# A change to a kernel

A Trainium2 kernel in raw Bass. Each change is traced through the code before it is run; then its result is given, and at the end why.

## The inputs

From the reference program:

~~~python
D_MODEL = 1024
BATCH = 1
SEQ = 512
DEPTH = 1
HEAD_DIM = 64
ATTN_HEADS = 8
ATTN_WIDTH = ATTN_HEADS * HEAD_DIM
ROPE_DIM = HEAD_DIM // 4
ROPE_THETA = 500000.0
DILATED_PATTERNS = ((128, 1), (512, 4), (2048, 16))
HG_HEADS = 4
HG_EXPAND = 128
HG_VDIM = 128
HG_KDIM = HG_HEADS * HG_EXPAND
HG_WIDTH = HG_HEADS * HG_VDIM
HG_CHUNK = 64
MIX_WIDTH = ATTN_WIDTH + HG_WIDTH
IN_SIZES = (ATTN_WIDTH, ATTN_WIDTH, ATTN_WIDTH, HG_KDIM, HG_KDIM, HG_WIDTH, HG_WIDTH)
IN_COLS = sum(IN_SIZES)
D_FF = 2816
EPS = 1e-6
NEG_INF = -1e30
DEPTH_2 = 2
N_HEADS = 8
N_KV = 2
HPG = N_HEADS // N_KV
ATTN_W = N_HEADS * HEAD_DIM
KV_W = N_KV * HEAD_DIM
CONV_CH = D_MODEL - ATTN_W
CONV_W = 3
D_MIX = ATTN_W + CONV_CH
CMP_BLOCK = 32
CMP_STRIDE = 16
CMP_HIDDEN = 256
SEL_BLOCK = 64
SEL_TOPN = 16
WINDOW = 512
WIN_QBLOCK = 128
SEL_QCHUNK = 64
N_EXPERTS = 8
TOP_K = 2
D_FF_EXPERT = 1408
N_DENSE = (DEPTH_2 + 1) // 2
N_MOE = DEPTH_2 // 2
ALPHA = (2 * DEPTH_2) ** 0.25
LN_EPS = 1e-5
def setup_inputs(seed=0):
    out = dict(first_inputs(seed))
    for name, value in second_inputs(seed + 1).items():
        if name != "x":
            out[name + "_2"] = value
    return out
def setup_inputs(seed=0):
    import zlib
    import numpy as np
    out = dict(_drawn_inputs(seed))
    spreads = {}
    factors = {'ffn1_norm': 3.188,
     'q_norm': 8.0,
     'k_norm': 8.0,
     'hg_out_norm': 4.497,
     'ffn2_norm': 5.525,
     'cmp_pos_2': 5.023,
     'cmp_b1_2': 8.0,
     'cmp_b2_2': 8.0}
    for name, (base, spread) in spreads.items():
        noise = np.random.default_rng([zlib.crc32(name.encode()), seed]).standard_normal(out[name].shape)
        drawn = base * np.exp(spread * noise) if base else spread * noise
        out[name] = jnp.asarray(drawn.astype(out[name].dtype))
    for name, factor in factors.items():
        out[name] = (out[name] * factor).astype(out[name].dtype)
    return out
~~~

## The kernel

This version passes the check below. Parts that the changes do not touch are left out, as marked.

~~~python
from contextlib import ExitStack
import numpy as np
import concourse.bass as bass
from concourse import mybir
F32 = mybir.dt.float32
F32R = mybir.dt.float32r
I32 = mybir.dt.int32
U32 = mybir.dt.uint32
ALU = mybir.AluOpType
ACT = mybir.ActivationFunctionType
AX = mybir.AxisListType
P = 128
# ... lines 13 to 15 left out
KD = D // P
# ... lines 17 to 51 left out
SLOT = 24 * TILE
ITEM = 16 * TILE
IDENT, ONES_D, ONES_H, ROT, HMASK, LESS_D = (P * i for i in range(6))
NCONST = 6 * P
# ... lines 56 to 67 left out
def stream_plan():
# ... lines 69 to 73 left out
        for part, n in enumerate(FF_PARTS):
            stage(f"{name}_up{part}", [ITEM] * n)
            stage(f"{name}_down{part}", [2 * n * TILE] * 4)
    ffn("ffn1")
# ... lines 78 to 93 left out
def build(nc, t, out):
    sizes, first = stream_plan()
    with ExitStack() as ctx:
# ... lines 97 to 100 left out
        consts = sb("consts", [P, NCONST])
        vecs = sb("vecs", [P, NVEC])
        stack1 = ExitStack()
        xT = sb("xT", [P, KD, S], on=stack1)
        xh = sb("xh", [P, KD, S], F32R, on=stack1)
        xl = sb("xl", [P, KD, S], F32R, on=stack1)
        raw = sb("raw", [P, 2, SLOT], on=stack1)
        wh = sb("wh", [P, 2, SLOT], F32R, on=stack1)
        wl = sb("wl", [P, 2, SLOT], F32R, on=stack1)
        rstd = sb("rstd", [P, S], on=stack1)
        with ExitStack() as ffn_scope:
            ah = sb("ah", [P, max(FF_PARTS), S], F32R, on=ffn_scope)
            al = sb("al", [P, max(FF_PARTS), S], F32R, on=ffn_scope)
            silu_t = sb("silu_t", [P, 2, S], on=ffn_scope)
# ... lines 115 to 169 left out
        with ExitStack() as moe:
# ... lines 171 to 190 left out
            mtab = sb("mtab", [P, sum(w for _, w in MTAB)], on=moe)
# ... lines 192 to 213 left out
        ps = ctx.enter_context(nc.psum_tensor("ps", [P, 8, S], F32))
        ident = consts[:, IDENT:IDENT + P]
# ... lines 216 to 218 left out
        raw_loaded = [sem("raw_loaded0"), sem("raw_loaded1")]
        hi_ready, lo_ready, item_done, evac_done = (sem(n) for n in ("hi_ready", "lo_ready", "item_done", "evac_done"))
        consts_loaded, vecs_loaded, stored = sem("consts_loaded"), sem("vecs_loaded"), sem("stored")
        x_loaded = [sem(f"x_loaded{i}") for i in range(KD)]
        raw_first, hi_first, lo_first = sem("raw_first"), sem("hi_first"), sem("lo_first")
# ... lines 224 to 227 left out
        act_chain, dve_chain = sem("act_chain"), sem("dve_chain")
        n_sum, n_sq, n_stat, n_rstd, n_out, n_mean, n_ctr, n_bias = (sem(n) for n in (
            "n_sum", "n_sq", "n_stat", "n_rstd", "n_out", "n_mean", "n_ctr", "n_bias"))
        RMS = {"ffn1": 0, "mix": 1, "ffn2": 2}
        RMS_GAIN = {"ffn1": "ffn1_norm", "mix": "mix_norm", "ffn2": "ffn2_norm"}
# ... lines 233 to 238 left out
        splits = ["ffn1", "mix", "mixed0", "ffn2", "ln_in", "mixed1", "ln1_0", "ln2_0", "mixed2", "tok"]
# ... lines 240 to 244 left out
        def by_part(ap, part):
            return ap.rearrange("p (m k c) -> p m k c", m=2, c=TILE)[:, :, 4 * part:4 * part + 4]
# ... lines 247 to 275 left out
        hk = raw[:, :, ITEM:ITEM + 2 * S]
# ... lines 277 to 288 left out
        def pe_block1_mixer(pe):
            nq, no = first["inq"], first["outh"]
            def stat(c):
# ... lines 292 to 294 left out
                nc.tensor.matmul(ps[:, 7], consts[:, ONES_H:ONES_H + P], rnq[:, c % 2], start=True, stop=True).then_inc(q_stat, 1)
# ... lines 296 to 330 left out
            def stat_h(h):
                pe.wait_ge(h_sq, h + 1)
                nc.tensor.matmul(ps[:, 4], consts[:, ONES_D:ONES_D + P], hn[:, 0], start=True, stop=True).then_inc(h_stat, 1)
            def dense(n, m, x):
                k, product = x // 3, x % 3
                tile = slice((m * KD + k) * TILE, (m * KD + k + 1) * TILE)
                w = wl if product == 2 else wh
                v = xl if product == 1 else xh
                return nc.tensor.matmul(ps[:, m], w[:, n % 2, tile], v[:, k], start=(x == 0), stop=(x == 23))
            def dense_tok(n, tt, i):
                k = (i + 4) % KD
                cols, tok = slice(k * 256, (k + 1) * 256), slice(tt * P, (tt + 1) * P)
                for product in range(3):
                    v = xl if product == 2 else xh
                    w = wl if product == 1 else wh
# ... lines 346 to 422 left out
            def dense_h(x):
# ... lines 424 to 433 left out
                mm = nc.tensor.matmul(ps[:, m], (wl if product == 2 else wh)[:, n % 2, tile], recurrent(wl if product == 1 else wh, k),
# ... lines 435 to 437 left out
            def dense_a(j, k):
# ... lines 439 to 443 left out
                for m in range(2):
                    tile = slice((m * 4 + k) * TILE, (m * 4 + k + 1) * TILE)
                    for product in range(3):
                        mm = nc.tensor.matmul(ps[:, 4 * (n % 2) + m], (wl if product == 2 else wh)[:, n % 2, tile],
# ... lines 448 to 530 left out
        def act_block1_mixer(act, chain):
# ... lines 532 to 544 left out
            def keys(h):
# ... lines 546 to 548 left out
                nc.scalar.copy(flat(ktok), ps[:, 3]).then_inc(h_ktok, 1)
# ... lines 550 to 560 left out
            def hi_h(h):
                act.wait_ge(h_rec, h + 1)
                nc.scalar.copy(recurrent(wh, h), hn[:, 2]).then_inc(h_hi, 1)
            def hold(c):
# ... lines 565 to 571 left out
                nc.scalar.copy(flat(xh[:, held(c)]), flat(pqk[:, 2 * c:2 * c + 2])).then_inc(qk_hi, 1)
# ... lines 573 to 597 left out
            def copy(s):
                c, i = unit1(s)
                if s >= 4:
                    act.wait_ge(b_pv, s // 2 - 1)
                for g in range(2):
                    act.wait_ge(b_turned, 2 * s + g + 1)
                    nc.scalar.copy(pt1[:, (s // 2) % 2, 0:i + 1, g, s % 2],
                                   ps[:, 4 + g, 0:(i + 1) * P].rearrange("p (j q) -> p j q", q=P)).then_inc(b_copied, 1)
            def out_hi(c):
                act.wait_ge(b_pv, 2 * c + 2)
                nc.scalar.copy(xh[:, c], ps[:, 6 + c % 2]).then_inc(x_hi, 1)
            for s in range(STEPS1 + 4):
                if s < STEPS1:
                    exp(s)
                if 0 <= s - 2 < STEPS1:
                    copy(s - 2)
# ... lines 614 to 623 left out
        def dve_block1_mixer(dve, chain):
            nq, no = first["inq"], first["outh"]
            hmask = consts[:, HMASK:HMASK + P].bitcast(I32)
# ... lines 627 to 664 left out
            def finish(h):
# ... lines 666 to 672 left out
                nc.vector.tensor_tensor(recurrent(wl, h), hn[:, 2], recurrent(wh, h).bitcast(F32), ALU.subtract).then_inc(h_lo, 1)
# ... lines 674 to 717 left out
            def add_half(q):
                n, m = no + q // 2, q % 2
                dve.wait_ge(item_done, n + 1) if m else dve.wait_ge(p_half, 6 + q // 2 + 1)
                nc.vector.tensor_tensor(xT[:, q], ps[:, m], xT[:, q], ALU.add).then_inc(evac_done if m else p_evac, 1)
# ... lines 722 to 752 left out
        cs = raw[:, 0, ITEM:ITEM + 2 * 16 * NPAD].rearrange("p (g i c n) -> p g i c n", g=2, i=NT, c=4)
        ptc = raw[:, 1, ITEM:ITEM + NT * 2 * P].rearrange("p (i g q) -> p i g q", i=NT, g=2)
# ... lines 755 to 765 left out
        def pe_mixer(pe, l, mixed_early):
            n0, nb = first[f"cmp{l + 1}"], first[f"conv{l + 1}"]
            u0, t0 = STEPS1 + STEPS * l, NT * l
            def conv(q, lo, hi):
                n, m, bank = nb + q // 2, q % 2, q % 2
                for x in range(lo, hi):
# ... lines 772 to 782 left out
                    w = wl if product == 2 else wh
# ... lines 784 to 787 left out
            for j in range(4):
# ... lines 789 to 795 left out
                for hh in range(2):
                    for c in range(8):
# ... lines 798 to 801 left out
                        nc.tensor.matmul(dst, wh[:, slot, cols], x2, start=(j % 2 == 0 and c == 0), stop=False)
# ... lines 803 to 891 left out
        def act_mixer(act, chain, l):
# ... lines 893 to 895 left out
            for j in range(4):
# ... lines 897 to 901 left out
                if j == 0:
                    for kv in range(2):
                        act.wait_ge(d_window, 2 * l + kv + 1)
                        nc.scalar.copy(windows(kv)[:, :, 0], wnf.rearrange("p c g n -> p c (g n)")).then_inc(d_hi, 1)
                else:
                    act.wait_ge(item_done, n + 1)
                    dst = qh[:, 2 * j - 2:2 * j] if j < 3 else kh[:]
                    nc.scalar.copy(flat(dst), flat(ps[:, in_bank(l + 1, j):in_bank(l + 1, j) + 2])).then_inc(q_hi, 1)
# ... lines 910 to 921 left out
            def conv_in(q):
                act.wait_ge(v_half, 6 * l + q // 2 + 1)
                nc.scalar.copy(cz[:, q // 2], ps[:, 0]).then_inc(v_u, 1)
            def half_split(n, h):
                act.wait_ge(raw_loaded[n % 2], (n // 2 + 1) * 16)
                act.wait_ge(item_done, n - 1)
                cols = slice(h * (ITEM // 2), (h + 1) * (ITEM // 2))
                ins = nc.scalar.copy(wh[:, n % 2, cols], raw[:, n % 2, cols])
                if h:
                    ins.then_inc(hi_ready, 1)
# ... lines 932 to 943 left out
            def copy(s):
                t, i, b, c = unit_of(s)
                if s >= 4:
                    act.wait_ge(b_pv, u0 // 2 + s // 2 - 1)
                for g in range(2):
                    act.wait_ge(b_turned, 2 * (u0 + s) + g + 1)
                    nc.scalar.copy(pt2[:, (s // 2) % 2, 0:i + 1, g, s % 2],
                                   ps[:, 4 + g, 0:(i + 1) * P].rearrange("p (j q) -> p j q", q=P)).then_inc(b_copied, 1)
            def copy_cmp(t):
                act.wait_ge(c_turned, t0 + t + 1)
                nc.scalar.copy(ptc[:, TILES[t]].rearrange("p g q -> p (g q)"), ps[:, 4, 0:2 * P]).then_inc(c_copied, 1)
            def out_hi(t):
                act.wait_ge(o_done, t0 + t + 1)
                i = TILES[t]
                nc.scalar.copy(qh[:, :, i * P:(i + 1) * P], ps[:, 6 + t % 2].rearrange("p (c q) -> p c q", c=4)).then_inc(o_hi, 1)
            for s in range(STEPS + 4):
                if s < STEPS:
                    exp(s)
                if 0 <= s - 2 < STEPS:
                    copy(s - 2)
# ... lines 964 to 977 left out
                for c in range(4):
                    if s == chunk_end(8 + c) + 2:
                        act.wait_ge(v_conv, 4 * l + c + 1)
                        nc.scalar.copy(conv_part(wh, c), cy[:, c]).then_inc(x_hi, 1)
        def dve_mixer(dve, chain, l):
# ... lines 983 to 986 left out
            for j in range(4):
# ... lines 988 to 993 left out
                if j == 0:
# ... lines 995 to 997 left out
                    for kv in range(2):
# ... lines 999 to 1014 left out
                        if kv:
                            dve.sem_inc(evac_done, 1)
# ... lines 1017 to 1030 left out
            for j in range(4):
# ... lines 1032 to 1034 left out
                if j % 2 == 0:
                    dve.sem_inc(evac_done, 1)
# ... lines 1037 to 1046 left out
                dve.sem_inc(d_hidden, 1)
            def half_split(n, h):
                dve.wait_ge(hi_ready, n + 1)
                cols = slice(h * (ITEM // 2), (h + 1) * (ITEM // 2))
                ins = nc.vector.tensor_tensor(wl[:, n % 2, cols], raw[:, n % 2, cols], wh[:, n % 2, cols].bitcast(F32), ALU.subtract)
# ... lines 1052 to 1065 left out
            def conv_out(q):
# ... lines 1067 to 1074 left out
                dve.sem_inc(v_conv, 1)
# ... lines 1076 to 1144 left out
            for s in range(STEPS + 4):
# ... lines 1146 to 1167 left out
                for c in range(4):
                    if s == chunk_end(8 + c) + 3:
                        dve.wait_ge(x_hi, base + c + 1)
                        nc.vector.tensor_tensor(conv_part(wl, c), cy[:, c], conv_part(wh, c).bitcast(F32), ALU.subtract).then_inc(x_lo, 1)
# ... lines 1172 to 1205 left out
        def sp_moe(sp):
            def load(expert, n):
                src = t["moe"][bass.ds(expert * NI + n, 1) if not isinstance(expert, int) else slice(expert * NI + n, expert * NI + n + 1)]
                sp.dma_start(raw_m[:, n % RAWS, 0:moe_size(n)],
                             src.rearrange("o p c -> (o p) c")[:, 0:moe_size(n)]).then_inc(e_raw[n % RAWS], 16)
            sp.wait_ge(evac_done, len(sizes))
            for n in range(RAWS):
                load(0, n)
            sp.dma_start(lastrow[:], t["lastrow"].to_broadcast([P, 2 * D])).then_inc(lastrow_loaded, 16)
            for tt in range(NT):
                sp.wait_ge(m_rows, 2 * tt + 2)
                sp.dma_start(rows_dram[tt * P:(tt + 1) * P], xtok[:, tt]).then_inc(rows_stored, 16)
            sp.wait_ge(y_zero, 1)
            sp.wait_ge(e_gather, 32)
            for part in range(2 * NT):
                sp.dma_start(y_dram[part * P:(part + 1) * P], yin[:, 0, 0]).then_inc(y_cleared, 16)
            for n in range(RAWS, NI):
                sp.wait_ge(e_done, n - RAWS + 1)
                load(0, n)
            sp.wait_ge(m_list, 1)
            passes = sp.value_load(plan[0:1, 0, NP_AT:NP_AT + 1], min_val=NE, max_val=NE + EXTRA)
            with sp.Fori(0, passes - 1) as q:
                expert = sp.value_load(plan[0:1, 1, bass.ds(q + 1, 1)], min_val=0, max_val=NE - 1)
                for n in range(NI):
                    sp.wait_ge(e_done, q * NI + (NI + n - RAWS + 1))
                    load(expert, n)
            for tt in range(NT):
                sp.wait_ge(f_row, tt + 1)
                sp.dma_start(out[tt * P:(tt + 1) * P], xtok[:, tt]).then_inc(stored, 16)
            sp.wait_ge(stored, 16 * NT)
        def pool_moe(pool):
# ... lines 1237 to 1240 left out
            def gather_next(p):
                pool.wait_ge(e_gidx, p + 2)
                pool.wait_ge(e_xturn, p * 2 + 2)
                pool.sem_inc(e_ready, 1)
# ... lines 1245 to 1252 left out
            with pool.Fori(0, passes - 1) as p:
# ... lines 1254 to 1258 left out
                pool.sem_inc(e_ready, 1)
# ... lines 1260 to 1262 left out
                pool.sem_inc(e_stored, 1)
# ... lines 1264 to 1269 left out
        def pe_moe(pe):
            pe.wait_ge(tables3, 16)
            for k in range(KD):
                g = k % 4
                pe.wait_ge(n_bias, KD * LN["ln1_1"] + k + 1)
                mm = nc.tensor.matmul(ps[32 * g:32 * g + 32, 4], router[:, k], xT[:, k], start=(k < 4), stop=(k >= 4))
            mm.then_inc(m_logits, 1)
            def turn_rows(b):
# ... lines 1278 to 1280 left out
                for kk in range(4):
                    mm = nc.tensor.transpose(ps[:, b % 4, kk * P:(kk + 1) * P], xT[:, 4 * kh + kk, tt * P:(tt + 1) * P], ident)
# ... lines 1283 to 1297 left out
            def index(p):
                pe.wait_ge(e_pick, p + 1)
                if not isinstance(p, int):
# ... lines 1301 to 1451 left out
        def act_moe(act, chain):
            for b in range(8):
                tt, kh = b // 2, b % 2
                act.wait_ge(m_turned, b + 1)
                nc.scalar.copy(xtok[:, tt, kh * S:(kh + 1) * S], ps[:, b % 4]).then_inc(m_rows, 1)
            act.wait_ge(m_pair, 1)
            nc.scalar.activation(pair[:, 0], pair[:, 0], ACT.Exp).then_inc(m_pair_exp, 1)
            def split(p, n, ahead=0):
                act.wait_ge(e_raw[n % RAWS], ((p + ahead) * (NI // RAWS) + (n // RAWS + 1)) * 16)
                if not (isinstance(p, int) and n < SPLITS):
                    act.wait_ge(e_done, (p + ahead) * NI + (n - SPLITS + 1))
                cols = slice(0, moe_size(n))
                nc.scalar.copy(wmh[:, n % SPLITS, cols], raw_m[:, n % RAWS, cols]).then_inc(e_hi, 1)
            def x_hi_part(p, part):
                act.wait_ge(e_xturn, p * 2 + (part + 1))
                dst = xg_hi[:, 4 * part:4 * part + 4].rearrange("p k c -> p (k c)")
                nc.scalar.copy(dst, ps[:, part]).then_inc(e_xhi, 1)
                if part:
                    nc.scalar.copy(xg_tail.rearrange("p k c -> p (k c)"), ps[:, 2, 0:KD * TAIL]).then_inc(e_xtail, 1)
            split(0, 0)
            split(0, 1)
            act.sem_inc(e_y_act, 1)
# ... lines 1474 to 1477 left out
            def one_pass(p, final):
# ... lines 1479 to 1484 left out
                def hidden(j):
                    act.wait_ge(e_turn, p * 3 + (j + 1))
                    n = ways(j)
                    nc.scalar.copy(gg_hi[:, 4 * j:4 * j + n].rearrange("p k c -> p (k c)"), ps[:, 4, 0:n * P]).then_inc(e_ghi, 1)
                    nc.scalar.copy(gg_tail[:, j, 0:32 * n], ps[:, 5, 0:32 * n]).then_inc(e_gtail, 1)
# ... lines 1490 to 1521 left out
        def dve_moe(dve, chain):
# ... lines 1523 to 1609 left out
            dve.sem_inc(e_stored, 1)
            dve.sem_inc(e_glo, 1)
# ... lines 1612 to 1677 left out
                    if n == 3 and not final:
                        row = dve.value_load(plan[0:1, 0, bass.ds(p + 1, 1)], min_val=0, max_val=BLOCKS * NE - 1)
                        expert = dve.value_load(plan[0:1, 1, bass.ds(p + 1, 1)], min_val=0, max_val=NE - 1)
                        choose(p + 1, bass.ds(row, 1), bass.ds(expert, 1))
                    if n == 5:
                        current()
                        place()
                    if n == 8 and not final:
                        dve.wait_ge(e_gather, p * 32 + 32)
                        dve.wait_ge(e_sidx, p + 1)
                        indices(p + 1)
                dve.wait_ge(e_done, p * NI + NI)
                nc.vector.tensor_scalar(y_rows[:, S:D], ps[:, 7], cur[:, 0:1], None, ALU.mult).then_inc(e_y_dve, 1)
            with dve.Fori(0, passes - 1) as p:
                one_pass(p, False)
            one_pass(dve.value_load(plan[0:1, 1, NP_AT:NP_AT + 1], min_val=NE - 1, max_val=NE + EXTRA - 1), True)
            def finish(tt):
                dve.wait_ge(f_rstd, tt + 1)
                chain.then(nc.vector.scalar_tensor_tensor(xtok[:, tt], flat(ps[:, AT_BANK[tt]:AT_BANK[tt] + 2]), mv[:, tt, 0:1], lastrow[:, 0:D],
                                                          ALU.subtract, ALU.mult))
                nc.vector.scalar_tensor_tensor(xtok[:, tt], xtok[:, tt], mv[:, tt, 3:4], lastrow[:, D:2 * D],
                                               ALU.mult, ALU.add).then_inc(f_row, 1)
            dve.wait_ge(lastrow_loaded, 16)
            for tt in range(NT):
                dve.wait_ge(f_sum, tt + 1)
                for half in range(2):
                    ins = nc.vector.bn_stats(bn[:, tt, half], ps[:, AT_BANK[tt] + half])
                chain.then(ins)
                nc.vector.bn_aggr(mv[:, tt, 0:2], bn[:, tt].rearrange("p h s -> p (h s)")).then_inc(f_stat, 1)
                if tt >= 1:
                    finish(tt - 1)
            finish(NT - 1)
        @block.sync
        def _(sp):
# ... lines 1712 to 1717 stand in the diff
                        sp.wait_ge(lo_ready, n - 1)
# ... lines 1719 to 1724 stand in the diff
                for part, n in enumerate(FF_PARTS):
                    load_items(first[f"{name}_up{part}"], n, ITEM, t[f"{name}_up"][at:at + n])
                    load_items(first[f"{name}_down{part}"], 4, 2 * n * TILE, t[f"{name}_down{part}"])
                    at += n
            load_ffn("ffn1")
            load_items(first["inh"], 6, ITEM, t["inh"])
            load_items(first["tokh"], 2, ITEM, t["tokh"])
            load_items(first["inq"], 4, ITEM, t["inq"])
            load_items(first["tokv"], 2, ITEM, t["tokv"])
            load_items(first["outh"], 4, ITEM // 2, t["outh"])
            load_items(first["outa"], 4, ITEM // 2, t["outa"])
            load_ffn("ffn2")
            for l in range(2):
                load_items(first[f"in{l + 1}"], 4, ITEM, t[f"in{l + 1}"][0:4])
                load_items(first[f"tok{l + 1}"], 1, KD * 280, t[f"tok{l + 1}"])
                load_items(first[f"cmp{l + 1}"], 4, ITEM, t[f"cmp{l + 1}"])
                load_items(first[f"conv{l + 1}"], 6, ITEM, t[f"in{l + 1}"][4:10])
                load_items(first[f"out{l + 1}"], 4, ITEM, t[f"out{l + 1}"])
                if l == 0:
                    load_ffn("ffn3")
            sp_moe(sp)
        def act_split(n, slot, half, size):
            nc.scalar.wait_ge(raw_loaded[slot], (half + 1) * 16)
            if not (isinstance(n, int) and n < 2):
                nc.scalar.wait_ge(item_done, n - 1)
            nc.scalar.copy(wh[:, slot, 0:size], raw[:, slot, 0:size]).then_inc(hi_ready, 1)
        def dve_split(n, slot, half, size):
            nc.vector.wait_ge(hi_ready, n + 1)
            nc.vector.tensor_tensor(wl[:, slot, 0:size], raw[:, slot, 0:size], wh[:, slot, 0:size].bitcast(F32),
                                    ALU.subtract).then_inc(lo_ready, 1)
        def ahead(split, n, slot, half, size, j, count):
            if isinstance(j, int) and j == count - 1:
                if n + 1 == len(sizes):
                    return
# ... lines 1759 to 1763 left out
            def then(self, ins):
                self.n += 1
                ins.then_inc(self.s, 1)
                self.eng.wait_ge(self.s, self.n)
        @block.gpsimd
        def _(pool):
# ... lines 1770 to 1777 left out
            sum_squares("ffn1")
# ... lines 1779 to 1791 left out
            def norm_sums(name, n):
                i = LN[name]
                for c in range(6):
                    pool.wait_ge(evac_done, n - 2 + c // 2)
                    if c == 0:
                        ins = nc.gpsimd.tensor_copy(part_sum[:], xT[:, 0])
                    else:
                        pool.wait_ge(n_sum, LN_SUMS * i + c)
                        ins = nc.gpsimd.tensor_tensor(part_sum[:], part_sum[:], xT[:, c], ALU.add)
                    ins.then_inc(n_sum, 1)
                for c in range(4):
                    pool.wait_ge(n_sq, LN_SQUARES * i + c + 1)
                    if c == 0:
                        ins = nc.gpsimd.tensor_copy(part_square, squares_of[0])
                    else:
                        pool.wait_ge(n_sum, LN_SUMS * i + 6 + c)
                        ins = nc.gpsimd.tensor_tensor(part_square, part_square, squares_of[c], ALU.add)
                    ins.then_inc(n_sum, 1)
            def norm_bias(name):
                for c in range(KD):
                    pool.wait_ge(x_lo, split_base[name] + c + 1)
                    nc.gpsimd.tensor_scalar(xT[:, c], xT[:, c], vec(LN_AFFINE[name][1])[:, c:c + 1], None, ALU.add).then_inc(n_bias, 1)
            def mixer_tables(l):
                pool.dma_start(mask2[:], t["mask2"]).then_inc(tables2, 16)
                pool.dma_start(cmask[:], t["cmask"]).then_inc(tables2, 16)
                pool.dma_start(cmpw[:], t[f"cmpw{l}"]).then_inc(tables2, 16)
            sum_squares("ffn2")
            for l, name in enumerate(("ln_in", "ln2_0")):
                norm_sums(name, first[f"ffn{l + 2}_down1"] + 3)
                pool.wait_ge(x_lo, split_base[name] + KD)
                mixer_tables(l)
                norm_bias(name)
                if l:
                    pool.wait_ge(evac_done, first["out2"] + 1)
                    pool.dma_start(mtab[:], t["mtab"]).then_inc(tables3, 16)
                norm_sums(f"ln1_{l}", first[f"out{l + 1}"] + 3)
                if l == 0:
                    norm_bias("ln1_0")
            pool_moe(pool)
        @block.scalar
# ... lines 1832 to 1840 stand in the diff
                at, i = 8 * RMS[name], c if i is None else i
                if i >= 4:
                    act.wait_ge(r_sum, at + i - 3)
                elif at:
                    act.wait_ge(r_sum, at)
                nc.scalar.activation(sq[:, i % 4], xT[:, c], ACT.Square).then_inc(r_sq, 1)
            def rms_rstd(name):
                act.wait_ge(r_stat, RMS[name] + 1)
                chain.then(nc.scalar.activation(rstd[:], ps[:, 2], ACT.Ln, bias=EPS))
                nc.scalar.activation(rstd[:], rstd[:], ACT.Exp, scale=-0.5).then_inc(r_rstd, 1)
            def norm_stats(name, n):
                i = LN[name]
                act.preload_act_table_set(LN_EXP)
                for c in range(KD):
                    if c < 6:
                        act.wait_ge(n_ctr, 2 * KD * i + c + 1)
                    else:
                        act.wait_ge(evac_done, n + 1)
                    nc.scalar.activation(squares_of[c], xT[:, c], ACT.Square).then_inc(n_sq, 1)
                act.wait_ge(n_mean, 2 * i + 2)
                nc.scalar.activation(mean_square, ps[:, 3], ACT.Square, scale=float(KD) ** 0.5).then_inc(n_sq, 1)
                act.wait_ge(n_stat, i + 1)
                chain.then(nc.scalar.activation(rstd[:], ps[:, 6], ACT.Ln, bias=LN_EPS))
                nc.scalar.activation(rstd[:], rstd[:], ACT.Exp, scale=-0.5).then_inc(n_rstd, 1)
            def norm_hi(name):
                i, b = LN[name], vec(LN_AFFINE[name][1])
                for k in range(KD):
                    act.wait_ge(n_out, KD * i + k + 1)
                    if name in split_base:
                        nc.scalar.activation(xh[:, k], xT[:, k], ACT.Identity, bias=b[:, k:k + 1]).then_inc(x_hi, 1)
                    else:
                        nc.scalar.activation(xT[:, k], xT[:, k], ACT.Identity, bias=b[:, k:k + 1]).then_inc(n_bias, 1)
            def ffn(name, ups, after=None, norm=None):
                for part, count in enumerate(FF_PARTS):
                    n0 = first[f"{name}_up{part}"]
                    u0 = ups + (FF_PARTS[0] if part else 0)
                    def up(n, slot, half, j):
                        ahead(act_split, n, slot, half, ITEM, j, count)
                        if name in RMS:
                            if isinstance(j, int) and j == 0 and part == 0:
# ... lines 1881 to 1883 left out
                        else:
                            act.wait_ge(item_done, n + 1)
                            src = ps[:, 4 * slot]
                        nc.scalar.activation(silu_t[:, slot], src, ACT.Silu).then_inc(silu_ready, 1)
                        if name in RMS:
                            act.wait_ge(gated_ready, j + (u0 + 1))
                        else:
                            act.wait_ge(evac_done, n + 1)
                        dst = ah[:, j] if isinstance(j, int) else ah[:, bass.ds(j, 1)].rearrange("p o s -> p (o s)")
                        nc.scalar.copy(dst, gated[:, slot]).then_inc(hidden_hi, 1)
                    item_loop(act, n0, count, up, peel_last=True, peel_first=part == 0)
                    size = 2 * count * TILE
                    def down(n, slot, half, j):
                        ahead(act_split, n, slot, half, size, j, 4)
                        if part and after:
                            act.wait_ge(evac_done, n + 1)
                            for c in (2 * j, 2 * j + 1):
                                rms_hi(after, c)
                                rms_square(after, c)
                    if part:
                        for j in range(4):
                            n = first[f"{name}_down{part}"] + j
                            down(n, n % 2, n // 2, j)
                        if norm:
                            norm_stats(norm, n)
                            norm_hi(norm)
                    else:
                        item_loop(act, first[f"{name}_down{part}"], 4, down, peel_last=True)
            def out_items(l, norm):
                for j in range(4):
                    n = first[f"out{l}"] + j
                    ahead(act_split, n, n % 2, n // 2, ITEM, j, 4)
                norm_stats(norm, n)
# ... lines 1917 to 1933 stand in the diff
                act_split(n + 1, (n + 1) % 2, (n + 1) // 2, sizes[n + 1])
                if j == 0:
                    act.preload_act_table_set(LN_EXP)
                    rms_rstd("mix")
                if j in (2, 4, 5, 6, 7):
                    act_gates(act, (2, 4, 5, 6, 7).index(j))
            act_block1_mixer(act, chain)
            for j in range(4):
                n = first["outa"] + j
                if j < 3:
                    act_split(n + 2, n % 2, (n + 2) // 2, sizes[n + 2])
                pair = LATE_FIRST[2 * j:2 * j + 2]
                if j == 3:
                    act.wait_ge(item_done, n + 1)
                    for c in LATE_FIRST[4:6]:
                        rms_hi("ffn2", c)
                act.wait_ge(evac_done, n + 1)
                if j == 3:
                    for c in pair:
                        rms_hi("ffn2", c)
                for i, c in enumerate(pair):
                    rms_square("ffn2", c, 2 * j + i)
                if j < 2:
                    for c in pair:
                        rms_hi("ffn2", c)
            ffn("ffn2", FF, norm="ln_in")
            act_mixer(act, chain, 0)
            out_items(1, "ln1_0")
            ffn("ffn3", 2 * FF, norm="ln2_0")
            act_mixer(act, chain, 1)
            out_items(2, "ln1_1")
            act_moe(act, chain)
        @block.vector
        def _(dve):
            chain = Chain(dve, dve_chain)
            def rms_lo(name, c, i=None):
                dve.wait_ge(x_hi, split_base[name] + (c if i is None else i) + 1)
                nc.vector.scalar_tensor_tensor(xl[:, c], xT[:, c], vec(RMS_GAIN[name])[:, c:c + 1], xh[:, c].bitcast(F32),
                                               ALU.mult, ALU.subtract).then_inc(x_lo, 1)
            def norm_shift(name, old):
                i = LN[name]
                dve.wait_ge(n_mean, 2 * i + 1)
                for c in range(KD):
                    by = -float(KD) / 6.0 / (1.0 if c < 6 else old)
                    nc.vector.scalar_tensor_tensor(xT[:, c], ps[:, 2], by, xT[:, c], ALU.mult, ALU.add).then_inc(n_ctr, 1)
                dve.wait_ge(n_ctr, 2 * KD * i + KD)
            def norm(name, n):
# ... lines 1981 to 1984 left out
                for k in range(KD):
                    nc.vector.tensor_tensor(xT[:, k], xT[:, k], ps[:, 3], ALU.subtract).then_inc(n_ctr, 1)
                dve.wait_ge(n_ctr, 2 * KD * (i + 1))
                dve.wait_ge(n_rstd, i + 1)
                def low(k):
                    dve.wait_ge(x_hi, split_base[name] + k + 1)
                    nc.vector.scalar_tensor_tensor(xl[:, k], xT[:, k], vec(b)[:, k:k + 1], xh[:, k].bitcast(F32), ALU.add,
                                                   ALU.subtract).then_inc(x_lo, 1)
                split = name in split_base
                for k in range(KD):
                    nc.vector.scalar_tensor_tensor(xT[:, k], xT[:, k], vec(g)[:, k:k + 1], rstd[:], ALU.mult,
# ... lines 1996 to 2000 left out
            def ffn(name, ups, old, new, after=None, norm_name=None):
                for part, count in enumerate(FF_PARTS):
                    n0 = first[f"{name}_up{part}"]
                    u0 = ups + (FF_PARTS[0] if part else 0)
                    def up(n, slot, half, j):
                        ahead(dve_split, n, slot, half, ITEM, j, count)
                        u = j + u0
                        if name in RMS:
                            if isinstance(j, int) and j == 0 and part == 0:
# ... lines 2010 to 2015 left out
                            nc.vector.tensor_tensor(gated[:, slot], silu_t[:, slot], scaled[:, slot, 1],
                                                    ALU.mult).then_inc(gated_ready, 1)
                            dve.wait_ge(gated_ready, u + 1)
                        else:
                            dve.wait_ge(silu_ready, u + 1)
                            if not (isinstance(u, int) and u < 2):
                                dve.wait_ge(hidden_lo, u - 1)
                            nc.vector.tensor_tensor(gated[:, slot], silu_t[:, slot], ps[:, 4 * slot + 1],
                                                    ALU.mult).then_inc(evac_done, 1)
                        dve.wait_ge(hidden_hi, u + 1)
                        if isinstance(j, int):
# ... lines 2027 to 2033 left out
                    def down(n, slot, half, j):
                        ahead(dve_split, n, slot, half, size, j, 4)
                        if part and norm_name and j == 3:
                            norm_shift(norm_name, 1.0)
                        if part == 0 and name == "ffn3":
                            dve.wait_ge(n_bias, KD * 2)
                        add_to_x(n, slot, j, old if part == 0 else 1.0, new)
                        if part and after:
                            dve.wait_ge(evac_done, n + 1)
                            for c in (2 * j, 2 * j + 1):
                                rms_lo(after, c)
                    if part:
                        for j in range(4):
                            n = first[f"{name}_down{part}"] + j
                            down(n, n % 2, n // 2, j)
                        if norm_name:
                            norm(norm_name, n)
                    else:
                        item_loop(dve, first[f"{name}_down{part}"], 4, down, peel_last=True)
            def add_to_x(n, slot, j, old, new):
                dve.wait_ge(item_done, n + 1)
                x2 = xT[:, 2 * j:2 * j + 2] if isinstance(j, int) else xT[:, bass.ds(j * 2, 2)]
                x2 = x2.rearrange("p c s -> p (c s)")
                new2 = ps[:, 4 * slot:4 * slot + 2].rearrange("p c s -> p (c s)")
                if old == 1.0:
                    ins = nc.vector.scalar_tensor_tensor(x2, new2, new, x2, ALU.mult, ALU.add)
                else:
                    assert new == 1.0
                    ins = nc.vector.scalar_tensor_tensor(x2, x2, old, new2, ALU.mult, ALU.add)
                ins.then_inc(evac_done, 1)
            def out_items(l, norm_name):
                for j in range(4):
                    n = first[f"out{l}"] + j
                    ahead(dve_split, n, n % 2, n // 2, ITEM, j, 4)
                    if j == 0:
                        dve.wait_ge(n_bias, KD * (2 * l - 1))
                    if j == 3:
# ... lines 2071 to 2085 stand in the diff
                slot = n % 2
                dve_split(n + 1, 1 - slot, (n + 1) // 2, sizes[n + 1])
                if j in (2, 4, 5, 6):
                    dve_gates(dve, chain, (2, 4, 5, 6).index(j))
                if j == 0:
                    dve.wait_ge(r_rstd, RMS["mix"] + 1)
                if j == 6:
                    chain.then(nc.vector.memset(att[:], 0.0))
                    dve.wait_ge(r_turned, 1)
                    chain.then(nc.vector.tensor_copy(rtok[:], ps[:, 2].rearrange("p (t c) -> p t c", t=NT)[:, :, 0]))
                dve.wait_ge(item_done, n + 1)
                if j < 6:
                    dst = (hf, hq, hg)[j // 2][:, 2 * (j % 2):2 * (j % 2) + 2]
                    nc.vector.tensor_tensor(dst, ps[:, 4 * slot:4 * slot + 2], rstd[:].unsqueeze(1).to_broadcast([P, 2, S]),
                                            ALU.mult).then_inc(evac_done, 1)
                else:
                    nc.vector.tensor_tensor(itok[:, j - 6], ps[:, 4 * slot:4 * slot + 2].rearrange("p a (b c) -> p (a b) c", b=2),
                                            rtok[:].unsqueeze(2).to_broadcast([P, NT, 256]), ALU.mult).then_inc(evac_done, 1)
            dve_block1_mixer(dve, chain)
            for j in range(4):
                n = first["outa"] + j
                if j < 3:
                    dve_split(n + 2, n % 2, (n + 2) // 2, sizes[n + 2])
                add_to_x(n, n % 2, (j + 2) % 4, 1.0, 1.0)
                if j < 2:
                    for i in (2 * j, 2 * j + 1):
                        rms_lo("ffn2", LATE_FIRST[i], i)
            for i in range(4, KD):
                rms_lo("ffn2", LATE_FIRST[i], i)
            ffn("ffn2", FF, 1.0, 0.5, norm_name="ln_in")
            dve_mixer(dve, chain, 0)
            out_items(1, "ln1_0")
            ffn("ffn3", 2 * FF, ALPHA, 1.0, norm_name="ln2_0")
            dve_mixer(dve, chain, 1)
# ... lines 2120 to 2122 left out
        def _(pe):
# ... lines 2124 to 2127 left out
            def wait_item(n):
                pe.wait_ge(lo_ready, n + 1)
                if not (isinstance(n, int) and n < 2):
                    pe.wait_ge(evac_done, n - 1)
            def norm_middle(name):
                pe.wait_ge(n_sum, LN_SUMS * LN[name] + 6)
                nc.tensor.matmul(ps[:, 2], consts[:, ONES_D:ONES_D + P], part_sum[:], start=True, stop=True).then_inc(n_mean, 1)
            def norm_end(name, n):
                i, ones = LN[name], consts[:, ONES_D:ONES_D + P]
# ... lines 2137 to 2142 left out
                nc.tensor.matmul(ps[:, 3], ones, xT[:, 6], start=True, stop=False)
                nc.tensor.matmul(ps[:, 3], ones, xT[:, 7], start=False, stop=True).then_inc(n_mean, 1)
# ... lines 2145 to 2149 left out
                nc.tensor.matmul(ps[:, 6], consts[:, LESS_D:LESS_D + P], mean_square, start=False, stop=True).then_inc(n_stat, 1)
            def rms_stat(name):
                pe.wait_ge(r_sum, 8 * RMS[name] + 8)
                pe.wait_ge(consts_loaded, 16)
                nc.tensor.matmul(ps[:, 2], consts[:, ONES_D:ONES_D + P], ssum[:], start=True, stop=True).then_inc(r_stat, 1)
            def columns(stage, count, chunks, hi_x, lo_x, ready, base, order=None, rms=None, norm=None):
                order = order or range(chunks)
                def step(n, slot, half, j):
                    eager = isinstance(j, int) and j == 0
                    if not (eager and stage == "ffn1_up0"):
                        wait_item(n)
                    for i, k in enumerate(order) if eager else ():
# ... lines 2162 to 2164 left out
                        for m in range(2):
                            tile = slice((m * chunks + k) * TILE, (m * chunks + k + 1) * TILE)
                            mm = split_product(ps[:, 4 * slot + m], wh[:, slot, tile], wl[:, slot, tile],
                                               hi_x[:, k], lo_x[:, k], i, chunks - 1)
                    last = isinstance(j, int) and j == count - 1
                    for m in range(2) if not eager else ():
                        if m and last and norm:
                            norm_middle(norm)
                        for k in range(chunks):
                            tile = slice((m * chunks + k) * TILE, (m * chunks + k + 1) * TILE)
                            mm = split_product(ps[:, 4 * slot + m], wh[:, slot, tile], wl[:, slot, tile],
# ... lines 2176 to 2182 left out
            def mixed_products(l, n, units):
                slot, bank = n % 2, 4 * ((n - first[f"out{l}"]) % 2)
                for m, i, k in units:
# ... lines 2186 to 2190 left out
                    hi_x, lo_x = (conv_part(wh, k - 4), conv_part(wl, k - 4)) if k >= 4 else (qh[:, k], ql[:, k])
                    tile = slice((m * KD + k) * TILE, (m * KD + k + 1) * TILE)
                    mm = split_product(ps[:, bank + m], wh[:, slot, tile], wl[:, slot, tile], hi_x, lo_x, i, KD - 1)
# ... lines 2194 to 2217 left out
                        norm_end(norm, n)
            def in_columns(l, norm):
                for j in range(4):
                    n = first[f"in{l}"] + j
                    slot, bank = n % 2, in_bank(l, j)
                    pe.wait_ge(lo_ready, n + 1)
                    if j < 2:
                        pe.wait_ge(evac_done, n - 1)
                    units = [(k, m) for k in range(KD) for m in range(2)] if j == 0 else [(k, m) for m in range(2) for k in range(KD)]
                    for k, m in units:
                        if j == 0:
                            pe.wait_ge(x_lo, split_base[norm] + k + 1)
                        tile = slice((m * KD + k) * TILE, (m * KD + k + 1) * TILE)
                        mm = split_product(ps[:, bank + m], wh[:, slot, tile], wl[:, slot, tile], xh[:, k], xl[:, k], k, KD - 1)
                    mm.then_inc(item_done, 1)
            def tokens(n, width):
                slot = n % 2
                wait_item(n)
                for tt in range(NT):
                    if width == 256:
                        dst = ps[:, 4 * slot + tt // 2, (tt % 2) * 256:(tt % 2) * 256 + 256]
                    else:
                        dst = ps[:, 4 * slot + tt, 0:width]
                    tok = slice(tt * P, (tt + 1) * P)
                    for k in range(KD):
                        cols = slice(k * width, (k + 1) * width)
                        nc.tensor.matmul(dst, xh[:, k, tok], wh[:, slot, cols], start=(k == 0), stop=False)
                        nc.tensor.matmul(dst, xh[:, k, tok], wl[:, slot, cols], start=False, stop=False)
                        mm = nc.tensor.matmul(dst, xl[:, k, tok], wh[:, slot, cols], start=False, stop=(k == KD - 1))
                mm.then_inc(item_done, 1)
            def ffn(name, split, ups, norm=None):
                for part, count in enumerate(FF_PARTS):
                    columns(f"{name}_up{part}", count, KD, xh, xl, x_lo, split_base[split],
                            order=LATE_FIRST if name == "ffn2" and part == 0 else None,
# ... lines 2252 to 2257 stand in the diff
            for tt in range(NT):
                mm = nc.tensor.transpose(ps[:, 2, tt * P:(tt + 1) * P], rstd[:, tt * P:(tt + 1) * P], ident)
            mm.then_inc(r_turned, 1)
            for j in range(2):
                tokens(first["tokh"] + j, 256)
            pe_block1_mixer(pe)
            ffn("ffn2", "ffn2", FF, "ln_in")
            in_columns(1, "ln_in")
            tokens(first["tok1"], 280)
            pe_mixer(pe, 0, mixed_early)
            mixed_columns(1, "ln1_0")
            ffn("ffn3", "ln1_0", 2 * FF, "ln2_0")
            in_columns(2, "ln2_0")
            tokens(first["tok2"], 280)
            pe_mixer(pe, 1, mixed_early)
            mixed_columns(2, "ln1_1")
            pe_moe(pe)
def up_layout(w1, w3):
    a = np.stack([w1, w3]).reshape(2, KD, P, -1, P)
    return np.ascontiguousarray(a.transpose(3, 2, 0, 1, 4)).reshape(a.shape[3], P, ITEM)
def column_layout(w):
    k, m = w.shape
    a = w.reshape(k // P, P, m // (2 * P), 2, P)
    return np.ascontiguousarray(a.transpose(2, 1, 3, 0, 4)).reshape(m // (2 * P), P, 2 * k)
def token_layout(w, width):
    a = w.reshape(KD, P, -1, width)
    return np.ascontiguousarray(a.transpose(2, 1, 0, 3)).reshape(a.shape[2], P, KD * width)
def expert_layout(wg, wu, wd):
    w = np.zeros((NE, NI, P, 2 * D), np.float32)
    starts = [0, 256, 512, 768, 1024, 1216, 1408]
    for grp in range(6):
        cols = slice(starts[grp], starts[grp + 1])
        both = np.concatenate([wg[:, :, cols], wu[:, :, cols]], axis=2)
# ... lines 2291 to 2298 left out
def shape_constants():
    p = np.arange(P)[:, None]
    q = np.arange(P)[None, :]
    consts = np.zeros((P, NCONST), np.float32)
    consts[:, IDENT:IDENT + P] = p == q
    consts[:, ONES_D:ONES_D + P] = 1.0 / D
    consts[:, LESS_D:LESS_D + P] = -1.0 / D
    consts[:, ONES_H:ONES_H + P] = (p // HD == q // HD) / HD
# ... lines 2307 to 2309 left out
    consts[:, ROT:ROT + P] = (p == partner) & (d < 2 * half)
    consts[:, HMASK:HMASK + P] = ((p // CHUNK == q // CHUNK) & (p <= q)).astype(np.int32).view(np.float32)
# ... lines 2312 to 2332 left out
    return {"cmask": cmask, "consts": consts, "mask1": mask1, "mask2": mask2, "rope": rope, "reset": reset}
def lay_out(i):
# ... lines 2335 to 2337 left out
    t = {"xT": np.ascontiguousarray(x.T.reshape(KD, P, S).transpose(1, 0, 2))}
# ... lines 2339 to 2350 left out
    for k in ("consts", "mask1", "rope", "reset"):
        t[k] = c[k]
    for name in ("ffn1", "ffn2"):
# ... lines 2354 to 2404 left out
    t["mtab"] = np.concatenate([np.asarray(parts[n], np.float32) for n, _ in MTAB], axis=1)
# ... lines 2406 to 2419 left out
~~~

## The check

Each version is built for the chip and then run in the instruction-level simulator with its race detector on. The run must end, and the outputs must be finite and agree with the reference within bounds. A version can fail by a data race, a semaphore race, a deadlock, NaN or inf, wrong values, a read of memory that it has not written, or a refusal by the build. The simulator fills memory that was never written with NaN and refuses most reads of bytes that still belong to an earlier tile. The race detector takes semaphore waits and drains, with what follows from them, as order. Queue order serves between TensorE's matmuls and transposes, except in the row-tile case below; on another engine it does not order a compute instruction's write after an earlier compute instruction's read, whatever the distance. It also counts as data races, when nothing orders them, two engines on one PSUM bank and 32-partition quadrant, reads included; two matmuls from different row tiles of one tiling mode into one bank and quadrant; and two Pool instructions in which different Q7 cores both read or both write the same 16 partitions, the cores being counted from each operand's start partition. A wait on an engine's compute instruction covers its earlier compute instructions. Most reads of SBUF or PSUM bytes last written under another tensor's name are refused, padding included.

## Change 1, to the kernel above

~~~diff
--- before.py
+++ after.py
@@ -1712,6 +1712,8 @@
             for part in range(2):
                 sp.dma_start(by_part(raw[:, 0, 0:ITEM], part), by_part(t["ffn1_up"][0], part)).then_inc(
                     raw_loaded[0] if part else raw_first, 16)
+            for c in range(4, KD):
+                sp.dma_start(xT[:, c], t["xT"][:, c]).then_inc(x_loaded[c], 16)
             def load_items(n0, count, size, source):
                 def step(n, slot, half, j):
                     if not (isinstance(n, int) and n < 2):
@@ -1719,6 +1721,8 @@
                     at = source[j] if isinstance(j, int) else source[bass.ds(j, 1)].rearrange("o p c -> (o p) c")
                     if not (isinstance(n, int) and n == 0):
                         sp.dma_start(raw[:, slot, 0:size], at).then_inc(raw_loaded[slot], 16)
+                    if isinstance(n, int) and n == 1:
+                        sp.dma_start(consts[:], t["consts"]).then_inc(consts_loaded, 16)
                 item_loop(sp, n0, count, step)
             def load_ffn(name):
                 at = 0
@@ -1832,9 +1836,8 @@
         def _(act):
             chain = Chain(act, act_chain)
             act.dma_start(vecs[:], t["vecs"]).then_inc(vecs_loaded, 16)
-            for c in range(KD):
+            for c in range(4):
                 act.dma_start(xT[:, c], t["xT"][:, c]).then_inc(x_loaded[c], 16)
-            act.dma_start(consts[:], t["consts"]).then_inc(consts_loaded, 16)
             def rms_hi(name, c):
                 nc.scalar.activation(xh[:, c], xT[:, c], ACT.Copy, scale=vec(RMS_GAIN[name])[:, c:c + 1]).then_inc(x_hi, 1)
             def rms_square(name, c, i=None):
@@ -1917,17 +1920,13 @@
                 norm_hi(norm)
             act.preload_act_table_set(LN_EXP)
             act.wait_ge(vecs_loaded, 16)
-            for part in range(2):
-                for c in range(4 * part, 4 * part + 4):
-                    act.wait_ge(x_loaded[c], 16)
-                    rms_hi("ffn1", c)
-                    if c % 4 == 0:
-                        act.wait_ge(raw_loaded[0] if part else raw_first, 16)
-                        nc.scalar.copy(by_part(wh[:, 0, 0:ITEM], part), by_part(raw[:, 0, 0:ITEM], part)).then_inc(
-                            hi_ready if part else hi_first, 1)
-                    if c:
-                        rms_square("ffn1", c - 1)
+            for c in range(KD):
+                act.wait_ge(x_loaded[c], 16)
+                rms_hi("ffn1", c)
+                if c:
+                    rms_square("ffn1", c - 1)
             rms_square("ffn1", KD - 1)
+            act.sem_inc(hi_ready, 1)
             ffn("ffn1", 0, "mix")
             for j in range(8):
                 n = first["inh"] + j
@@ -2071,15 +2070,18 @@
                         norm_shift(norm_name, ALPHA)
                     add_to_x(n, j % 2, j, ALPHA, 1.0)
                 norm(norm_name, n)
+            chain.then(nc.vector.memset(silu_t[:, 0], 0.0))
             dve.wait_ge(vecs_loaded, 16)
             for part in range(2):
                 for c in range(4 * part, 4 * part + 4):
-                    rms_lo("ffn1", c)
                     if c % 4 == 0:
-                        dve.wait_ge(hi_ready if part else hi_first, 1)
+                        dve.wait_ge(raw_loaded[0] if part else raw_first, 16)
+                        nc.vector.tensor_copy(by_part(wh[:, 0, 0:ITEM], part), by_part(raw[:, 0, 0:ITEM], part)).then_inc(hi_first, 1)
+                        dve.wait_ge(hi_first, part + 1)
                         nc.vector.tensor_tensor(by_part(wl[:, 0, 0:ITEM], part), by_part(raw[:, 0, 0:ITEM], part),
                                                 by_part(wh[:, 0, 0:ITEM].bitcast(F32), part), ALU.subtract).then_inc(
                                                     lo_ready if part else lo_first, 1)
+                    rms_lo("ffn1", c)
             ffn("ffn1", 0, 1.0, 0.5, "mix")
             for j in range(8):
                 n = first["inh"] + j
@@ -2252,6 +2254,9 @@
                             rms=name if name in RMS and part == 0 else None)
                     columns(f"{name}_down{part}", 4, count, ah, al, hidden_lo, ups, norm=norm if part else None)
                     ups += count
+            pe.wait_ge(dve_chain, 1)
+            for _ in range(6):
+                nc.tensor.matmul(ps[:, 7], silu_t[:, 0, 0:P], silu_t[:, 0], start=True, stop=True)
             ffn("ffn1", "ffn1", 0)
             columns("inh", 6, KD, xh, xl, x_lo, split_base["mix"], rms="mix")
             pe.wait_ge(r_rstd, 2)
~~~

### Trace

**Step 1. The hunks, in order.**
- SP head: xT chunks 4..7 are now loaded by SP, each raising its own `x_loaded[c]` by 16.
- SP `step`: after the item 1 load, `consts` is loaded, with `consts_loaded` += 16.
- ACT head: only chunks 0..3 are loaded, and the `consts` load is gone.
- ACT prologue: the two `wh` half copies are removed with their waits on `raw_first` and `raw_loaded[0]`. A bare `act.sem_inc(hi_ready, 1)` takes the place of the increment.
- DVE prologue: adds a memset of `silu_t[:, 0]` through `chain`. DVE itself waits for the raw halves, copies them to `wh`, raises `hi_first` twice and subtracts into `wl`. `rms_lo` moves after the weights.
- PE: waits `dve_chain` >= 1, then issues six fp32 matmuls from `silu_t[:, 0]` into PSUM bank 7.

**Step 2. xT loads.** ACT covers c = 0..3 and SP covers c = 4..7, so every chunk is loaded once on its own semaphore. ACT waits `x_loaded[c], 16` before `rms_hi("ffn1", c)` for c = 0..7. `rms_square` c-1 follows the wait for c, and square 7 follows wait 7. DVE's `rms_lo` reads xT after `x_hi` >= c+1, an ACT increment made after that wait. All eight chunks are ordered on the printed lines.

**Step 3. Is `consts` still loaded exactly once?** The load needs `isinstance(n, int) and n == 1`. `item_loop` is left out. Item 0 must reach `step` as a Python int, or `n == 0` would not suppress a second load of item 0 and `raw_loaded[0]` would be off. The slot must be static, as in `raw_loaded[slot]`, a Python list index, so a rolled loop goes by pairs and peeling 0 suggests peeling 1 with it. That is an inference, since the deciding lines are not printed. If n = 1 were a register expression, `pe.wait_ge(consts_loaded, 16)` would hang. The existing `n < 2` guard agrees with items 0 and 1 both being ints. No other n equals 1, so it cannot load twice. Readers in `rms_stat` still wait for 16.

**Step 4. The `hi_ready` count.** Previously it was 1 after item 0's second half. Now the sequencer raises it to 1, perhaps while ACT's squares are in flight. Who waits for 1? The old wait was DVE's, and it is removed. `dve_split` waits `hi_ready, n + 1` and starts at n = 1 through `ahead`, so it wants 2. `act_split(1)` comes later on ACT and raises it on completion of its copy, giving 2 only after that copy. Item 2's increment gives 3 and follows on the same in-order queue. A wait for 2 therefore needs both the bare increment and item 1's copy, and no other pair can meet it. The final count is unchanged.

**Step 5. DVE's item 0 halves.**
- Part 0: waits `raw_first` >= 16, copies half 0, `hi_first` becomes 1, waits 1, subtracts, `lo_first` becomes 1.
- Part 1: waits `raw_loaded[0]` >= 16, copies, `hi_first` becomes 2, waits `part + 1` = 2, subtracts, `lo_ready` becomes 1.

The same-engine read of `wh` after its write has a semaphore between, which the Trainium skill's Vector page requires because the pipeline drain does not make it safe. Could item 2's load also supply the 16 on `raw_loaded[0]`? SP holds that load for `lo_ready` >= n-1 = 1, which comes after DVE's wait. So 16 can only be item 0's second half, and the same increment protects `raw` slot 0 against overwrite while DVE reads it.

**Step 6. Removed waits on ACT.** ACT no longer touches `raw` or `wh` slot 0 for item 0. Its next write there is item 2: `raw_loaded[0]` >= 32 and `item_done` >= 1. PE's item 0 reads are covered by `item_done`. DVE's write to `wh` is ordered before it if PE awaited the `lo_first`/`lo_ready` increments. Those waits sit in left-out lines 2162-2164, but they served `wl` in the same way before. `act_split(1)` has its own wait on `raw_loaded[1]` and uses slot 1.

**Step 7. Legality and value of the copy.** `by_part` gives [128, 2, 4, TILE] on both sides, three free dimensions, the same view that the subtract uses. DVE already writes F32R outputs in `wl` and `xl`. The copy's output dtype is F32R, so it rounds on write like the ACT copy did. Even if the rounding differed slightly, `wl` is computed from the stored `wh`, so hi + lo follows the weight.

**Step 8. Later `rms_lo`.** DVE handles weights half 0, x_lo 1..4, weights half 1, x_lo 5..8. Does anything in front of DVE need its x_lo first? ACT's prologue waits only on DMAs and on Pool's `r_sum`, which follows `r_sq`. SP issues both raw halves without a wait. PE needs lo_first and x_lo in sequence. No cycle arises.

**Step 9. The memset and `dve_chain`.** `Chain.then` raises to 1 and waits for 1. Later chain counts move by one through `self.n`. PE's wait for >= 1 can be met first only by the memset, since DVE itself waits for it before any next chain increment. Whether hidden code has an absolute `dve_chain` value is not shown; apart from PE's new wait, every printed use goes through the object.

**Step 10. Warm-up operands.** `silu_t[:, 0, 0:P]` is 128x128 and `silu_t[:, 0]` is 128x512, both fp32, written whole by the memset before the read, under the same name. The output is 512 fp32, exactly one bank. Other fp32 matmuls on `consts` have the same form. Zeros give zeros, so no NaN appears.

**Step 11. Who next writes `silu_t[:, 0]`?** ACT's Silu for item 0 writes it. In the RMS branch its source is left out, but its input depends on item 0's products through `scaled`, hence on PE's `item_done` >= 1. The warm-ups are issued earlier on PE, and matmuls complete in program order. That covers the write after the reads, and the memset behind them, transitively.

**Step 12. Bank 7.** ffn1 uses banks 4*slot + m = 0, 1, 4, 5, and its statistic uses bank 2. Bank 7's next printed users (`q_stat`, attention outputs) come in the mixer, long after PE increments that other engines await. Each group starts with `start=True`, so the has_written bits left by the warm-ups add nothing. No engine reads bank 7 during the warm-ups on the printed lines.

**Step 13. Weighing.** No fault follows from the printed lines. The riskiest new access is PE's read of `silu_t[:, 0]` against ACT's later Silu write; it is closed by the `item_done` chain after `pe.wait_ge(dve_chain, 1)`. The bare `hi_ready` increment is closed by the first wait being for 2. The remaining doubt is `item_loop` passing 1 as an int, which would end in a hang if false. The forecast is a pass.

Verdict before the run: it passes the check (chance of passing: 84 in 100).

### Result

The version passed the check. It also gave the right result on a Trainium2 chip.

## Why change 1 passed

A near version failed with a semaphore race:

~~~text
SemaphoreRace: Activation (I-1431) increments semaphore 102:hi_ready from 1 to 2 and is not ordered after DVE (I-3723)'s wait for it >= 1, which can be met by DVE (I-3721) (incremented it to 1) and also by this update: on hardware the wait may pass after either.
~~~

From that version to this one:

~~~diff
--- before.py
+++ after.py
@@ -1927,4 +1927,5 @@
                     rms_square("ffn1", c - 1)
             rms_square("ffn1", KD - 1)
+            act.sem_inc(hi_ready, 1)
             ffn("ffn1", 0, "mix")
             for j in range(8):
@@ -2076,7 +2077,6 @@
                     if c % 4 == 0:
                         dve.wait_ge(raw_loaded[0] if part else raw_first, 16)
-                        nc.vector.tensor_copy(by_part(wh[:, 0, 0:ITEM], part), by_part(raw[:, 0, 0:ITEM], part)).then_inc(
-                            hi_ready if part else hi_first, 1)
-                        dve.wait_ge(hi_ready if part else hi_first, 1)
+                        nc.vector.tensor_copy(by_part(wh[:, 0, 0:ITEM], part), by_part(raw[:, 0, 0:ITEM], part)).then_inc(hi_first, 1)
+                        dve.wait_ge(hi_first, part + 1)
                         nc.vector.tensor_tensor(by_part(wl[:, 0, 0:ITEM], part), by_part(raw[:, 0, 0:ITEM], part),
                                                 by_part(wh[:, 0, 0:ITEM].bitcast(F32), part), ALU.subtract).then_inc(
~~~

The likeliest break was `hi_ready`, because the change moves item 0's copy into `wh` from ACT to DVE. Every later wait counts item 0's unit: `dve_split` waits `hi_ready, n + 1`.

In the near version DVE's part 1 copy raised `hi_ready`, and DVE then waited for it >= 1. `act_split(1)` on ACT waits only on `raw_loaded[1]`, so nothing orders its increment after that wait or after DVE's own increment. The message says so: ACT's update (I-1431) is not ordered after DVE's wait (I-3723), which DVE's own increment (I-3721) or ACT's can meet. Met by ACT's increment, the wait would say nothing about the copy that the subtract reads. That effect on a chip was not run.

Here `act.sem_inc(hi_ready, 1)` supplies item 0's unit, so in the printed lines ACT alone raises `hi_ready`. The copy raises `hi_first`, which only DVE raises, and `dve.wait_ge(hi_first, part + 1)` asks for 1, then 2. The first wait on `hi_ready` asks for 2, which needs the bare increment and item 1's copy. The deciding rule, that different unordered increments must not be able to meet one wait, comes from the message. The need for a wait between DVE's copy and its subtract comes from the Trainium skill's VectorE page.

The trace in hindsight. The forecast was right. Steps 4 and 5 decided it: the `hi_ready` wait for 2 needs both ACT increments, and `hi_first` counts 1 and 2 from DVE alone. Recounted, both hold, as do item 2's waits in step 6 (`raw_loaded[0]` 32, `item_done` 1). Step 3 guessed from the left-out `item_loop` that item 1 arrives as an int; the run ended, so `consts` was loaded. Step 9 left hidden `dve_chain` values open and step 11 inferred the `item_done` chain through left-out lines; the clean run settles both for the checker. Steps 6 and 12 also leaned on unprinted lines, and step 7's rounding of the copy was assumed; the values passed.

To carry over. When a copy moves to another engine, check every semaphore it used to raise: give the new engine's own wait a semaphore that it alone raises, and let the old engine supply the unit that its later counts rely on.
